# A change to a kernel

A Trainium2 kernel in Tile for eight cores. Each change is traced through the code before it is run; then its result is given, and at the end why.

## The inputs

From the reference program:

~~~python
D_MODEL = 1024
BATCH = 1
SEQ = 1024
DEPTH = 1
GRID_W = 64
N_HEADS = 8
HEAD_DIM = 64
ATTN_W = N_HEADS * HEAD_DIM
NA_WIN_H = 8
NA_WIN_W = 16
SSM_W = 512
SSM_GROUP = 16
SSM_GROUPS = SSM_W // SSM_GROUP
SSM_STATE = 64
N_DIR = 2
DT_MIN = 1e-3
DT_MAX = 1e-1
LAMBDA_RE_MAX = -1e-4
N_BRANCH = 2
IN_COLS = 3 * ATTN_W + SSM_W + N_BRANCH * D_MODEL
D_FF = 2816
PLE_DIM = 256
RMS_EPS = 1e-6
kernel_name = "hybrid_natten_s5_macaron_block"
~~~

The reference program's inputs, by name, type and shape, before any split over the cores:

~~~text
x: bfloat16 [1, 1024, 1024]
p: bfloat16 [1, 1, 1024, 256]
ffn1_norm: bfloat16 [1, 1024]
ffn1_w_gate: bfloat16 [1, 1024, 2816]
ffn1_w_up: bfloat16 [1, 1024, 2816]
ffn1_w_down: bfloat16 [1, 2816, 1024]
mix_norm: bfloat16 [1, 1024]
w_in: bfloat16 [1, 1024, 4096]
na_rpb: bfloat16 [1, 8, 15, 31]
ssm_lam_re: bfloat16 [1, 2, 32, 64]
ssm_lam_im: bfloat16 [1, 2, 32, 64]
ssm_log_dt: bfloat16 [1, 2, 32]
ssm_b_re: bfloat16 [1, 2, 32, 64, 16]
ssm_b_im: bfloat16 [1, 2, 32, 64, 16]
ssm_c_re: bfloat16 [1, 2, 32, 16, 64]
ssm_c_im: bfloat16 [1, 2, 32, 16, 64]
ssm_d: bfloat16 [1, 512]
ssm_glu_w: bfloat16 [1, 512, 512]
ssm_glu_b: bfloat16 [1, 512]
w_attn_out: bfloat16 [1, 512, 1024]
w_ssm_out: bfloat16 [1, 512, 1024]
w_out: bfloat16 [1, 1024, 1024]
ffn2_norm: bfloat16 [1, 1024]
ffn2_w_gate: bfloat16 [1, 1024, 2816]
ffn2_w_up: bfloat16 [1, 1024, 2816]
ffn2_w_down: bfloat16 [1, 2816, 1024]
ple_norm: bfloat16 [1, 1024]
ple_w_gate: bfloat16 [1, 1024, 1024]
ple_w_proj: bfloat16 [1, 256, 1024]
final_norm: bfloat16 [1024]
~~~

## The kernel

This version passes the check below. Parts that the changes do not touch are left out, as marked.

~~~python
# ... lines 1 to 4 stand in the diff
    PhysicalAddress,
    get_dma_mask_from_physical,
    logical_to_physical_core_id,
)
BF = mybir.dt.bfloat16
FH = mybir.dt.float16
F32 = mybir.dt.float32
AF = mybir.ActivationFunctionType
# ... lines 13 to 17 left out
GROUPS = [list(range(8))]
NODE = 128
D = 1024
FT = 11
EPS = 1e-6
# ... lines 23 to 44 left out
def _constants():
    t = np.zeros((128, 512), np.float32)
    t[:, 0:128] = np.eye(128)
    for p in range(128):
        st = min(max(p % 64 - 8, 0), 48)
        t[p, 128:192] = -1e30
        t[p, 128 + st:128 + st + 16] = 0.0
# ... lines 52 to 58 stand in the diff
    def __init__(self, tc, ins, outs):
        self.tc, self.nc, self.ins, self.out = tc, tc.nc, ins, outs[0]
    def pair_send(self, dst, src):
        tc = self.tc
        with tc.collective(replica_groups=GROUPS, shared_outs=[dst], sems=1,
                           alternate_barrier_sems=True) as cc:
            for arm in tc.SwitchCoreId([ET.Pool], n=NODE):
                ps = arm.pa.phys
                peer = PhysicalAddress.from_phys(ps ^ 1)
                cc.remote_dma(
                    dst, src, remote_sem=cc.sems[0], pid=peer.pnc, routing_id=peer.rid,
# ... lines 70 to 89 stand in the diff
        ss = self.small.tile([128, 2], F32, name=f"ss_{name}")
        ms = self.small.tile([128, 2], F32, name=f"ms_{name}")
        for n in range(2):
            ns = slice(n * 512, n * 512 + 512)
            nc.scalar.activation(junk[:, ns], h[:, ns], AF.Square, accum_out=ss[:, n:n + 1], scale=1.0 / 32)
            if n == 0:
                nc.gpsimd.tensor_scalar(ms[:, 0:1], ss[:, 0:1], EPS, None, ALU.add)
        return ss, ms
# ... lines 98 to 106 stand in the diff
        r = self.rstd(sq or self.squares(h, name), name)
        hs = self.work.tile([128, D], FH, name="hs", tag="hs")
# ... lines 109 to 123 stand in the diff
            self.nc.tensor.matmul(ps[:], lhsT=self.ident, rhs=self.cons[:], start=True, stop=True)
    CHUNKS = ((0, 2), (2, 5), (5, 8), (8, 11))
    def load_gu(self, f, chunks, gate=None):
        nc = self.nc
        g = self.ins[f + "_w_gate"][0].rearrange("(k p) c -> p k c", p=128)
        u = self.ins[f + "_w_up"][0].rearrange("(k p) c -> p k c", p=128)
        gu = {}
        for a, b in chunks:
            n, off = (b - a) * 128, 4096 * a
            for j, src in ((0, g), (1, u)):
                t = self.arA.tile([128, 8, n], BF, name=f"{f}_{j}_{a}", offset=off + 16 * n * j)
                if gate is not None:
                    gate(t[:, 0, 0:1])
                nc.sync.dma_start(out=t[:], in_=src[:, :, a * 128:b * 128])
                for i in range(a, b):
                    gu[j, i] = t[:, :, (i - a) * 128:(i - a + 1) * 128]
        return gu
    def load_down(self, f, gate=None):
        nc = self.nc
        d = self.ins[f + "_w_down"][0].rearrange("(k p) c -> p k c", p=128)
        wd = self.arB.tile([128, FT, D], BF, name=f"{f}_d", offset=0)
# ... lines 145 to 148 left out
        return wd
    def ffn(self, gu, wd, xT, recv, own=None, hooks={}, tail=None):
        nc = self.nc
        hT = self.work.tile([128, FT, 2, 128], BF, name="hT", tag="hT")
        def project(ps, f, side):
            for j in range(2):
                o = ps[:, j, :].rearrange("p (s t) -> p s t", s=2)
                for k in range(8):
                    if side is None:
                        out, rhs = o, xT[:, :, k, :]
                    else:
                        out, rhs = o[:, side, :], xT[:, 1, k, :] if side else own[:, k, :]
                    nc.tensor.matmul(out, lhsT=gu[j, f][:, k, :], rhs=rhs, start=k == 0, stop=k == 7)
        def gate(ps, f):
            sil = self.work.tile([128, 256], F32, name="sil", tag="sil", bufs=2)
# ... lines 164 to 192 stand in the diff
                    tail()
        return ps
    def finish_ffn(self, ps, recv, res, name, after_recv=None):
        nc = self.nc
        xr = self.work.tile([128, D], F32, name="xr", tag="xr")
        nc.vector.scalar_tensor_tensor(xr[:], recv[:], 0.5, res, ALU.mult, ALU.add)
        if after_recv:
            after_recv(xr[:, 0:1])
        h = self.keep.tile([128, D], F32, name=name, tag="h", bufs=2)
        for n in range(2):
            ns = slice(n * 512, n * 512 + 512)
            nc.vector.scalar_tensor_tensor(h[:, ns], ps[:, ns], 0.5, xr[:, ns], ALU.mult, ALU.add)
        return h, self.squares(h, name)
    def ssm_load(self, eng):
        ins, sp = self.ins, self.ssm
# ... lines 208 to 211 left out
        eng.dma_start(out=ldt[:], in_=ins["ssm_log_dt"][0].rearrange("d g -> (d g)").partition_broadcast(128))
        self.ssm_raw = (lamraw, ldt)
    def ssm_load2(self, eng):
        ins, sp = self.ins, self.ssm
# ... lines 216 to 221 left out
        dn = sp.tile([4, 16], BF, name="dn")
        eng.dma_start(out=dn[:], in_=ins["ssm_d"][0].rearrange("(g i) -> g i", i=16))
# ... lines 224 to 227 left out
    def reduce_angle(self, a, shape, out=None):
        V, T = self.nc.vector, self.tmp
# ... lines 230 to 239 left out
    def ssm_prepare(self):
        nc, keep, sp, T = self.nc, self.keep, self.ssm, self.tmp
        V, G, idb = nc.vector, nc.gpsimd, self.ident
        self.n_tmp = 0
        lamraw, ldt, craw, bnat, dn = self.ssm_raw
# ... lines 245 to 258 left out
        mag, mag8 = T(), T()
        nc.scalar.activation(mag[:], ld[:], AF.Exp)
        nc.scalar.activation(mag8[:], ld[:], AF.Exp, scale=8.0)
        r1 = self.reduce_angle(ang, (128, 8))
        th8 = T()
        V.tensor_scalar(th8[:], r1[:], 8.0, None, ALU.mult)
        r8 = self.reduce_angle(th8, (128, 8))
        yield
        sin, sh = T(), T()
# ... lines 268 to 273 stand in the diff
        sh2, cos = T(), T()
        V.tensor_tensor(sh2[:], sh[:], sh[:], ALU.mult)
        V.tensor_scalar(cos[:], sh2[:], -2.0, 1.0, ALU.mult, ALU.add)
        V.tensor_tensor(P[:, 0, 1, :], cos[:], mag[:], ALU.mult)
        V.tensor_tensor(P[:, 1, 1, :], sin[:], mag[:], ALU.mult)
        def cmul(dst_re, dst_im, ar, ai, br, bi, shape):
# ... lines 280 to 284 left out
            V.tensor_tensor(dst_re, t1[:], t2[:], ALU.subtract)
            V.tensor_tensor(dst_im, t3[:], t4[:], ALU.add)
        for m in (1, 2, 4):
            sl, lo = slice(m + 1, 2 * m + 1), slice(1, m + 1)
            bc = lambda q: P[:, q, m, :].unsqueeze(1).to_broadcast([128, m, 8])
# ... lines 290 to 297 stand in the diff
        tb = self.ps_t.tile([128, 16, 8], BF, name="tpb", tag="tp")
        bv = bnat[:].rearrange("r j (p i) -> r i j p", i=16)
        for i in range(16):
            for j in range(2):
                nc.tensor.transpose(tb[j * 64:j * 64 + 64, i, :], bv[:, i, j, :], idb[0:8, 0:8])
        tcx = self.ps_t.tile([128, 8, 128], BF, name="tpc", tag="tp")
        nc.tensor.transpose(tcx[:, 0, :], fl(craw[:]), idb)
        nc.tensor.transpose(tcx[:, 1, 0:4], fl(d8[:]), idb[0:4, 0:4])
        Y1, Y1b = sp.tile([128, 8, 16], F32, name="Y1"), sp.tile([128, 8, 16], BF, name="Y1b")
        V.tensor_copy(Y1[:], tb[:].rearrange("p i d -> p d i"))
        V.tensor_copy(Y1b[:], Y1[:])
        cT, dcol = sp.tile([128, 128], BF, name="cT"), sp.tile([128, 4], F32, name="dcol")
# ... lines 310 to 314 left out
        V.tensor_tensor(l2[:], l2[:], l2b[:], ALU.add)
        V.reciprocal(inv[:], l2[:])
        pm1, limn, cr, ci = T(), T(), T(), T()
        V.tensor_scalar(pm1[:], P[:, 0, 1, :], -1.0, None, ALU.add)
        V.tensor_scalar(limn[:], lim, -1.0, None, ALU.mult)
        cmul(cr[:], ci[:], pm1[:], P[:, 1, 1, :], lre[:], limn[:], (128, 8))
# ... lines 321 to 329 stand in the diff
        X1 = sp.tile([128, 8, 16], F32, name="X1")
        X2 = sp.tile([128, 8, 16], F32, name="X2")
        Y2 = sp.tile([128, 8, 16], F32, name="Y2")
        V.tensor_scalar(fl(X1[:]), cT[:], self.sgn_pm[:], None, ALU.mult)
        V.tensor_scalar(fl(X2[:]), sw[:, 0, :], -1.0, None, ALU.mult)
        V.tensor_scalar(fl(Y2[:]), sw[:, 1, :], self.sgn_mp[:], None, ALU.mult)
        b16 = lambda t: t.unsqueeze(2).to_broadcast([128, 8, 16])
# ... lines 337 to 339 left out
            V.tensor_tensor(t2[:], b[:], b16(cb[:]), ALU.mult)
            V.tensor_tensor(o[:], t1[:], t2[:], op)
            return o
        BB1 = lin(Y1, cr, Y2, ci, ALU.add)
# ... lines 344 to 351 stand in the diff
        CL2 = sp.tile([128, 8, 9, 16], BF, name="CL2")
        VB = sp.tile([128, 8, 8, 16], BF, name="VB")
        def combine(eng, w1, w2, A, B, d, n):
            ds_, full = slice(d * 4, d * 4 + 4), [128, 4, n, 16]
            for wi, X, q in ((w1, A, 0), (w2, B, 1)):
                eng.tensor_tensor(wi[:, :, 0:n], X[:, ds_].unsqueeze(2).to_broadcast(full),
                                  Pk(q, d, n).unsqueeze(3).to_broadcast(full), ALU.mult)
        def vb(d):
            combine(G, w[2], w[3], BB1, BB2, d, 8)
# ... lines 361 to 364 left out
            G.tensor_tensor(o, a, b, ALU.add)
# ... lines 366 to 411 left out
        VM = keep.tile([128, 8, 128], BF, name="VM")
        VMS = keep.tile([128, 8, 128], BF, name="VMS")
# ... lines 414 to 424 left out
    def run(self):
        tc, nc, ins = self.tc, self.nc, self.ins
        from contextlib import ExitStack
        with ExitStack() as st:
            pool = lambda name, bufs=1, **kw: st.enter_context(tc.tile_pool(name=name, bufs=bufs, **kw))
            self.keep = keep = pool("keep")
            self.small = small = pool("small")
            self.work = work = pool("work")
            self.arW = arW = pool("arW")
            self.arA, self.arB = arA, arB = pool("arA"), pool("arB")
            PS = bass.MemoryType.PSUM
            self.ps_a = ps_a = pool("psa", 2, space=PS)
            self.ps_b = ps_b = pool("psb", 2, space=PS)
            self.ps_t = ps_t = pool("pst", 2, space=PS)
            st.enter_context(tc.manual_schedule(engines={ET.PE, ET.DVE, ET.Activation, ET.SP}))
            ssm_pool = tc.tile_pool(name="ssm", bufs=1)
# ... lines 441 to 452 stand in the diff
                nk = 4 if i == 4 else 8
                G.dma_start(out=graw[8 * i:8 * i + nk, :], in_=ins[n][0].rearrange("(k p) -> k p", p=128))
                if i == 0:
                    self.ssm_load(G)
            self.ssm_load2(nc.sync)
            rpb = work.tile([15, 31], BF, name="rpb")
            nc.sync.dma_start(out=rpb[:], in_=ins["na_rpb"][0][0])
            pt = work.tile([128, 256], BF, name="pt")
            nc.sync.dma_start(out=pt[:], in_=ins["p"][0][0])
            gu1 |= self.load_gu("ffn1", self.CHUNKS[1:])
            wd1 = self.load_down("ffn1")
            win = ins["w_in"][0].rearrange("(k p) c -> p k c", p=128)
            wq = arW.tile([128, 8, 4, 64], BF, name="wq", offset=32768)
            for j, base in enumerate((0, 512, 1536, 1024)):
                nc.sync.dma_start(out=wq[:, :, j, :], in_=win[:, :, bass.ds(pid * 64 + base, 64)])
            wgt = [arW.tile([128, 8, 512], BF, name=f"wgt{n}", offset=8192 * n) for n in range(4)]
            def load_gates(ns):
                for n in ns:
                    nc.sync.dma_start(out=wgt[n][:], in_=win[:, :, 2048 + n * 512:2048 + (n + 1) * 512])
            load_gates((0, 1))
            self.ident = idb = cons[:, 0:128]
            self.identh = idh = keep.tile([128, 128], FH, name="identh")
            V.tensor_copy(idh[:], idb)
            self.mhalf = small.tile([128, 1], F32, name="mhalf")
            V.memset(self.mhalf[:], -0.5)
            self.sgn_pm = small.tile([128, 1], F32, name="sgn_pm")
            self.sgn_mp = small.tile([128, 1], F32, name="sgn_mp")
            for t, s in ((self.sgn_pm, 1.0), (self.sgn_mp, -1.0)):
                V.memset(t[0:64], s)
# ... lines 482 to 488 stand in the diff
            V.tensor_copy(gains[:], tgn[:])
            g1, gm, g2, gp = (gains[:, 8 * i:8 * i + 8] for i in range(4))
            hglub = keep.tile([128, 4], F32, name="hglub")
            V.tensor_scalar(hglub[:], gains[:, 32:36], 0.5, None, ALU.mult)
# ... lines 493 to 498 stand in the diff
            def bias_table():
                tr = ps_t.tile([31, 16], BF, name="trpb", tag="tp")
                P_.transpose(tr[:, 0:15], rpb[:], idb[0:15, 0:15])
                rpbT = work.tile([31, 15], BF, name="rpbT", tag="rpbT")
                V.tensor_copy(rpbT[:], tr[:, 0:15])
                return rpbT
            def bias_table2(rpbT):
                tb = ps_b.tile([128, 64, 16], F32, name="tbias", tag="b")
                for kc in range(64):
                    P_.matmul(tb[:, kc, 0:15], lhsT=cons[0:31, 192 + 63 - kc:192 + 191 - kc],
                              rhs=rpbT[:], start=True, stop=True)
                for hp, d0 in ((slice(0, 64), 0), (slice(64, 128), 1)):
                    mk = cons[hp, 128:192].unsqueeze(1).to_broadcast([64, 15, 64])
# ... lines 512 to 517 left out
            step = lambda: next(prep)
# ... lines 519 to 521 left out
            recv1 = keep.tile([128, D], BF, name="recv1", tag="recv")
            ps = self.ffn(gu1, wd1, xT, recv1, hooks=hooks, tail=lambda: bias_table2(box[0]))
            step()
            dst = wgt[2]
            def after_recv(t):
                A.copy(wgt[2][:, 0, 0:1], t)
                load_gates((2, 3))
            h1, sq1 = self.finish_ffn(ps, recv1, xo[:, 0, :], "h1", after_recv)
            uT = work.tile([128, 8, 128], FH, name="uT", tag="uT")
            self.norm_T(h1[:], gm, uT, "m", sq1)
# ... lines 532 to 581 stand in the diff
            va = keep.tile([128, 8, 64], FH, name="va")
            geo, live = {}, {}
            for b in range(8):
                rs = min(max(2 * b - 4, 0), 8)
                geo[b] = (2 <= b <= 5, rs, 7 + rs - 2 * b)
            def scores(b):
                inner, rs, dr0 = geo[b]
                nk = 576 if inner else 512
                bias = fl(BT[:]) if inner else fl(TE[:])[:, dr0 * 64:dr0 * 64 + 512]
                S = ps_b.tile([128, D], F32, name="S", tag="b")
                for lo, hi in ((0, 512), (512, nk)):
                    if lo < hi:
                        P_.matmul(S[:, lo:hi], lhsT=qT[0:64, b * 128:(b + 1) * 128],
                                  rhs=kT[:, rs * 64 + lo:rs * 64 + hi], start=True, stop=False)
                        P_.matmul(S[:, lo:hi], lhsT=idb, rhs=bias[:, lo:hi], start=False, stop=True)
                mx = small.tile([128, 1], F32, name="mx", bufs=3)
                V.tensor_reduce(mx[:], S[:, 0:nk], AX.X, ALU.max, negate=True)
                P = arW.tile([128, 576], FH, name=f"P{b}", offset=16384 + 1152 * (b % 2))
                sm = small.tile([128, 1], F32, name="sm", bufs=3)
                A.activation(P[:, 0:nk], S[:, 0:nk], AF.Exp, bias=mx[:], accum_out=sm[:])
                live[b] = P, sm
            def flip_p(b):
                inner = geo[b][0]
                P, sm = live[b]
                tp = ps_t.tile([128, 5, 128], FH, name="tpP", tag="tp")
                for j in range(4):
                    P_.transpose(tp[:, j, :], P[:, j * 128:(j + 1) * 128], idh[:])
# ... lines 609 to 615 stand in the diff
                live[b] = PT, rc
            def values(b):
                inner, rs, _ = geo[b]
                PT, rc = live[b]
                O = ps_a.tile([128, 64], F32, name="O", tag="a")
                for j in range(4):
                    P_.matmul(O[:], lhsT=PT[:, j, :], rhs=va[:, rs // 2 + j, :], start=j == 0,
                              stop=j == 3 and not inner)
                if inner:
                    P_.matmul(O[:], lhsT=PT[0:64, 4, :], rhs=va[0:64, rs // 2 + 4, :],
                              start=False, stop=True)
                V.tensor_scalar(att[:, b, :], O[:], rc[:], None, ALU.mult)
            def transpose_v():
                tv = ps_t.tile([128, 8, 64], FH, name="tpv2", tag="tp")
                for j in range(8):
                    P_.transpose(tv[:, j, :], vT[64:128, j * 128:(j + 1) * 128], idh[64:128, 64:128])
                V.tensor_copy(va[:], tv[:])
            Ur = keep.tile([128, 4, 128], BF, name="Ur")
            vin = [arW.tile([128, 8, 128], F32, name="vin0", offset=25408),
# ... lines 635 to 655 stand in the diff
                    yo = fl(Y[:, g])
                    P_.matmul(yo, lhsT=U[:, g, :], rhs=TZ[:, g, :], start=True, stop=False)
                    for X, CM in ((XX[0], CM1), (XX[1], CM2)):
                        P_.matmul(yo, lhsT=X[:, g, 0:128], rhs=CM[:, g], start=False, stop=False)
                        P_.matmul(yo, lhsT=X[:, 4 + g, 1:129], rhs=CM[:, 4 + g], start=False,
                                  stop=X is XX[1])
                return Y
# ... lines 663 to 707 stand in the diff
                               alternate_barrier_sems=True) as cc:
                ny = cc.remote_dma_broadcast_einops(yr[:], gy[:], remote_sem=cc.sems[0],
                                                    rearrange="R (S c) t e -> S (c t) R e")
                na = cc.remote_dma_broadcast_einops(attr[:], att[:], remote_sem=cc.sems[1],
                                                    rearrange="R P S F -> S P R F")
                cc.wait_inc(cc.sems[0], ny, acquire=[yr[:]])
                cc.wait_inc(cc.sems[1], na, acquire=[attr[:]])
            four = work.tile([128, 4, 4, 128], BF, name="four", tag="hT")
            aT, yT, hy, y2 = (four[:, i] for i in range(4))
            tY = ps_t.tile([128, 4, 128], BF, name="tY", tag="tp")
            for k in range(4):
                P_.transpose(tY[:, k, :], fl(yr[:])[:, k * 128:(k + 1) * 128], idb)
            V.tensor_copy(yT, tY[:])
            A.mul(hy, tY[:], 0.5)
            tA = ps_t.tile([128, 4, 128], BF, name="tA", tag="tp")
            for k in range(4):
                P_.transpose(tA[:, k, :], fl(attr[:])[:, k * 128:(k + 1) * 128], idb)
# ... lines 725 to 731 stand in the diff
                for k in range(4):
                    P_.matmul(glp[:, c, :], lhsT=wglu[:, k, c * 128:(c + 1) * 128], rhs=yT[:, k, :],
                              start=k == 0, stop=k == 3)
            for c in range(4):
                A.activation(zt[:, c, :], glp[:, c, :], AF.Tanh, bias=hglub[:, c:c + 1], scale=0.5)
            V.scalar_tensor_tensor(fl(y2), fl(zt[:]), 1.0, fl(hy), ALU.add, ALU.mult)
            pa = ps_b.tile([128, 8, 128], F32, name="pa", tag="b")
            pb = ps_b.tile([128, 8, 128], F32, name="pb", tag="b")
            for src_, w, pp in ((aT, wao, pa), (y2, wso, pb)):
                for c in range(8):
                    for k in range(4):
                        P_.matmul(pp[:, c, :], lhsT=w[:, k, c * 128:(c + 1) * 128], rhs=src_[:, k, :],
                                  start=k == 0, stop=k == 3)
            ma = work.tile([128, 8, 128], BF, name="ma", tag="hs")
# ... lines 746 to 756 left out
            for ks in (range(0, 4), range(4, 8)):
                for n in range(2):
                    ns = slice(n * 512, n * 512 + 512)
                    for k in ks:
                        P_.matmul(po[:, ns], lhsT=mT[:, k, :], rhs=wout[:, k, ns], start=k == 0, stop=k == 7)
            for n in range(2):
                ns = slice(n * 512, n * 512 + 512)
# ... lines 764 to 770 left out
            wd2 = self.load_down("ffn2", lambda ap: G.tensor_copy(ap, x2T[:, 1, 0, 0:1]))
            wpg = arW.tile([128, 8, D], BF, name="wpg", offset=0)
# ... lines 773 to 777 left out
            fng = keep.tile([128, D], BF, name="fng", tag="TE")
            nc.sync.dma_start(out=fng[:], in_=ins["final_norm"][:].partition_broadcast(128))
            recv2 = keep.tile([128, D], BF, name="recv2", tag="recv")
            pT = work.tile([128, 2, 128], BF, name="pT")
            def token_p():
                tpp = ps_t.tile([128, 2, 128], BF, name="tpp", tag="tp")
                for k in range(2):
                    P_.transpose(tpp[:, k, :], pt[:, k * 128:(k + 1) * 128], idb)
                A.copy(pT[:], tpp[:])
            ps = self.ffn(gu2, wd2, x2T, recv2, own=x2o, hooks={5: token_p})
            pp = ps_b.tile([128, D], F32, name="pproj", tag="b")
            for n in range(2):
                ns = slice(n * 512, n * 512 + 512)
                for k in range(2):
                    P_.matmul(pp[:, ns], lhsT=pT[:, k, :], rhs=wpp[:, k, ns], start=k == 0, stop=k == 1)
            h3, sq3 = self.finish_ffn(ps, recv2, h2[:], "h3")
            uP = work.tile([128, 8, 128], FH, name="uP", tag="uT")
# ... lines 795 to 816 stand in the diff
~~~

## The check

Each version is built for the chip and then run in the instruction-level simulator with its race detector on. The run must end, and the outputs must be finite and agree with the reference within bounds. A version can fail by a data race, a semaphore race, a deadlock, NaN or inf, wrong values, a read of memory that it has not written, or a refusal by the build. The simulator fills memory that was never written with NaN and refuses most reads of bytes that still belong to an earlier tile. Tile gives a tile its slot at its first write; tiles of one tag take their slots in the order in which the code first writes them, while other ready work may be reordered; a deadlock over slots is found when the kernel is built.

## Change 1, to the kernel above

~~~diff
--- before.py
+++ after.py
@@ -1,4 +1,5 @@
 import math
+import ml_dtypes
 import numpy as np
 from concourse import bass, mybir
 from concourse.libnrt import (
@@ -52,7 +53,7 @@
     for j in range(31):
         t[j, 192 + 78 - j] = t[j, 192 + 142 - j] = 1.0
     t[:, 384:512] = np.arange(128)
-    return t
+    return t.astype(ml_dtypes.bfloat16)
 def fl(t):
     return t.rearrange("p a b -> p (a b)")
 class K:
@@ -70,20 +71,26 @@
                     dma_engine_mask=get_dma_mask_from_physical(ps, ps ^ 1),
                 )
             cc.wait_inc(cc.sems[0], 16, acquire=[dst])
-    def root_gather(self, every, mine):
-        tc = self.tc
-        with tc.collective(replica_groups=GROUPS, shared_outs=[every[:]], sems=1,
+    def gather_out(self, mine, pid):
+        tc, nc = self.tc, self.nc
+        parts = ((0, 2), (2, 4), (4, 6), (6, 8))
+        got = [self.arA.tile([128, b - a, D], BF, name=f"got{a}", offset=2048 * a) for a, b in parts]
+        with tc.collective(replica_groups=GROUPS, shared_outs=[t[:] for t in got], sems=4,
                            alternate_barrier_sems=True) as cc:
             for arm in tc.SwitchCoreId([ET.Pool], n=NODE):
                 r = arm.logical % 8
                 phys = [logical_to_physical_core_id(arm.logical - r + i) for i in range(8)]
+                mask = [get_dma_mask_from_physical(p, phys[0]) for p in phys]
                 root = PhysicalAddress.from_phys(phys[0])
-                cc.remote_dma(every[:, r, :], mine[:], remote_sem=cc.sems[0], pid=root.pnc,
-                              routing_id=root.rid,
-                              dma_engine_mask=get_dma_mask_from_physical(phys[r], phys[0]))
+                cc.remote_dma(got[r // 2][:, r % 2, :], mine[:], remote_sem=cc.sems[r // 2], pid=root.pnc,
+                              routing_id=root.rid, dma_engine_mask=mask[r])
                 if r == 0:
-                    inc = sum(get_dma_mask_from_physical(p, phys[0]).bit_count() for p in phys)
-                    cc.wait_inc(cc.sems[0], inc, acquire=[every[:]])
+                    for i, (a, b) in enumerate(parts):
+                        cc.wait_inc(cc.sems[i], sum(m.bit_count() for m in mask[a:b]), acquire=[got[i][:]])
+        o = self.out[0].rearrange("(r p) f -> p r f", r=8)
+        with tc.If(pid == 0):
+            for i, (a, b) in enumerate(parts):
+                (nc.sync, nc.scalar)[i % 2].dma_start(out=o[:, a:b], in_=got[i][:])
     def squares(self, h, name):
         nc = self.nc
         junk = self.work.tile([128, D], BF, name="junk", tag="junk")
@@ -98,9 +105,8 @@
     def rstd(self, s, name):
         nc = self.nc
         ss, ms = s
-        nc.gpsimd.tensor_scalar(ms[:, 1:2], ss[:, 1:2], ms[:, 0:1], None, ALU.add)
         r = self.small.tile([128, 1], F32, name=f"rstd_{name}")
-        nc.gpsimd.tensor_tensor(r[:], ms[:, 1:2], self.mhalf[:], ALU.pow)
+        nc.gpsimd.scalar_tensor_tensor(r[:], ss[:, 1:2], ms[:, 0:1], self.mhalf[:], ALU.add, ALU.pow)
         return r
     def norm_T(self, h, gain, dst3, name, sq=None):
         nc = self.nc
@@ -109,15 +115,14 @@
         for n in range(2):
             ns = slice(n * 512, n * 512 + 512)
             nc.vector.tensor_scalar(hs[:, ns], h[:, ns], r[:], None, ALU.mult)
-        tp = self.ps_t.tile([128, 8, 128], FH, name="tp", tag="tp")
+        cut = 5
+        tp = [self.ps_t.tile([128, 8, 128], FH, name=f"tp{i}", tag="tp") for i in range(2)]
         for k in range(8):
-            nc.tensor.transpose(tp[:, k, :], hs[:, k * 128:(k + 1) * 128], self.identh[:])
-        nc.vector.tensor_tensor(dst3[:, 0:4, :], tp[:, 0:4, :],
-                                gain[:, 0:4].unsqueeze(2).to_broadcast([128, 4, 128]), ALU.mult)
-        for k in (4, 5):
-            nc.scalar.activation(dst3[:, k, :], tp[:, k, :], AF.Copy, scale=gain[:, k:k + 1])
-        nc.vector.tensor_tensor(dst3[:, 6:8, :], tp[:, 6:8, :],
-                                gain[:, 6:8].unsqueeze(2).to_broadcast([128, 2, 128]), ALU.mult)
+            nc.tensor.transpose(tp[k >= cut][:, k, :], hs[:, k * 128:(k + 1) * 128], self.identh[:])
+        nc.vector.tensor_tensor(dst3[:, 0:cut, :], tp[0][:, 0:cut, :],
+                                gain[:, 0:cut].unsqueeze(2).to_broadcast([128, cut, 128]), ALU.mult)
+        for k in range(cut, 8):
+            nc.scalar.activation(dst3[:, k, :], tp[1][:, k, :], AF.Copy, scale=gain[:, k:k + 1])
     def warm(self, n):
         ps = self.ps_a.tile([128, 512], F32, name="warm", tag="a")
         for _ in range(n):
@@ -164,29 +169,35 @@
             nc.scalar.activation(sil[:], ps[:, 0, :], AF.Silu)
             nc.vector.tensor_tensor(hT[:, f].rearrange("p a b -> p (a b)"), sil[:], ps[:, 1, :],
                                     ALU.mult)
-        new = lambda: self.ps_a.tile([128, 2, 256], F32, name="gu", tag="a")
-        early = [(f, new()) for f in range(0 if own is None else 2)]
+        def new(f):
+            pool, tag = ((self.ps_a, "a"), (self.ps_b, "b"))[f // 2 % 2]
+            return pool.tile([128, 2, 256], F32, name="gu", tag=tag)
+        early = [(f, new(f)) for f in range(0 if own is None else 2)]
         for side in range(2):
             for f, ps in early:
                 project(ps, f, side)
         for f, ps in early:
             gate(ps, f)
         for f in range(len(early), FT):
-            ps = new()
+            ps = new(f)
             project(ps, f, None)
             gate(ps, f)
             if f in hooks:
                 hooks[f]()
         send = self.work.tile([128, D], BF, name="send", tag="send")
         for side in (1, 0):
-            ps = self.ps_b.tile([128, D], F32, name="dn", tag="b")
-            for n in range(2):
+            if side == 1:
+                halves = [self.ps_a.tile([128, 512], F32, name="dn", tag="a")[:] for _ in range(2)]
+            else:
+                ps = self.ps_b.tile([128, D], F32, name="dno", tag="b")
+                halves = [ps[:, 0:512], ps[:, 512:1024]]
+            for n, o in enumerate(halves):
                 ns = slice(n * 512, n * 512 + 512)
                 for f in range(FT):
-                    nc.tensor.matmul(ps[:, ns], lhsT=hT[:, f, side, :], rhs=wd[:, f, ns],
+                    nc.tensor.matmul(o, lhsT=hT[:, f, side, :], rhs=wd[:, f, ns],
                                      start=f == 0, stop=f == FT - 1)
                 if side == 1:
-                    (nc.scalar.copy, nc.vector.tensor_copy)[n](send[:, ns], ps[:, ns])
+                    (nc.scalar.copy, nc.vector.tensor_copy)[n](send[:, ns], o)
             if side == 1:
                 self.pair_send(recv[:], send[:])
                 if tail:
@@ -268,6 +279,9 @@
         nc.scalar.activation(sin[:], r1[:], AF.Sin)
         nc.scalar.activation(sh[:], r1[:], AF.Sin, scale=0.5)
         yield
+        swap = sp.tile([128, 2, 64], BF, name="swapm")
+        V.tensor_copy(swap[:, 0, :], idb[:, 64:128])
+        V.tensor_copy(swap[:, 1, :], idb[:, 0:64])
         P = T((128, 2, 9, 8))
         V.memset(P[:, 0, 0, :], 1.0)
         V.memset(P[:, 1, 0, :], 0.0)
@@ -290,8 +304,8 @@
             cmul(P[:, 0, sl, :], P[:, 1, sl, :], P[:, 0, lo, :], P[:, 1, lo, :], bc(0), bc(1),
                  (128, m, 8))
         A8 = keep.tile([128, 8, 128], F32, name="A8")
-        G.tensor_copy(A8[:], mag8[:].unsqueeze(2).to_broadcast([128, 8, 128]))
-        G.memset(A8[:, :, 0:1], 0.0)
+        nc.scalar.copy(A8[:], mag8[:].unsqueeze(2).to_broadcast([128, 8, 128]))
+        V.memset(A8[:, :, 0:1], 0.0)
         yield
         d8 = sp.tile([4, 8, 16], BF, name="d8")
         V.tensor_copy(d8[:], dn[:].unsqueeze(1).to_broadcast([4, 8, 16]))
@@ -321,9 +335,6 @@
         V.tensor_tensor(cr[:], cr[:], inv[:], ALU.mult)
         V.tensor_tensor(ci[:], ci[:], inv[:], ALU.mult)
         yield
-        swap = sp.tile([128, 2, 64], BF, name="swapm")
-        V.tensor_copy(swap[:, 0, :], idb[:, 64:128])
-        V.tensor_copy(swap[:, 1, :], idb[:, 0:64])
         sw = self.ps_b.tile([128, 2, 128], F32, name="sw", tag="b")
         nc.tensor.matmul(sw[:, 0, :], lhsT=fl(swap[:]), rhs=cT[:], start=True, stop=True)
         nc.tensor.matmul(sw[:, 1, :], lhsT=fl(swap[:]), rhs=fl(Y1b[:]), start=True, stop=True)
@@ -344,8 +355,8 @@
         yield
         BB2 = lin(Y2, cr, Y1, ci, ALU.subtract)
         Z = sp.tile([128, 8, 240], BF, name="Z")
-        G.memset(Z[:], 0.0)
-        G.tensor_copy(Z[:, :, 112:128], BB1[:])
+        V.memset(Z[:], 0.0)
+        V.tensor_copy(Z[:, :, 112:128], BB1[:])
         Pk = lambda q, d, n: P[:, q].rearrange("p k d -> p d k")[:, d * 4:d * 4 + 4, 0:n]
         w = [sp.tile([128, 4, 9, 16], F32, name=f"w{i}") for i in range(4)]
         CL1 = sp.tile([128, 8, 9, 16], BF, name="CL1")
@@ -441,12 +452,12 @@
             self.ssm = ssm_pool.__enter__()
             P_, V, A, G = nc.tensor, nc.vector, nc.scalar, nc.gpsimd
             self.cons = cons = keep.tile([128, 512], BF, name="cons")
-            G.dma_start(out=cons[:], in_=nc.inline_tensor(_constants(), name="c_all")[:])
+            A.dma_start(out=cons[:], in_=nc.inline_tensor(_constants(), name="c_all")[:])
             pid = nc.partition_id()
             own_ = (pid % 2) * 128
             xo = keep.tile([128, 2, D], BF, name="xo", tag="xo")
-            A.dma_start(out=xo[:, 0, :], in_=ins["x"][0][bass.ds(own_, 128), :])
-            A.dma_start(out=xo[:, 1, :], in_=ins["x"][0][bass.ds(128 - own_, 128), :])
+            nc.sync.dma_start(out=xo[:, 0, :], in_=ins["x"][0][bass.ds(own_, 128), :])
+            nc.sync.dma_start(out=xo[:, 1, :], in_=ins["x"][0][bass.ds(128 - own_, 128), :])
             gu1 = self.load_gu("ffn1", self.CHUNKS[:1])
             graw = work.tile([36, 128], BF, name="graw")
             for i, n in enumerate(("ffn1_norm", "mix_norm", "ffn2_norm", "ple_norm", "ssm_glu_b")):
@@ -482,7 +493,6 @@
                 V.memset(t[64:128], -s)
             sqx = [self.squares(xo[:, s, :], f"x{s}") for s in range(2)]
             prep = self.ssm_prepare()
-            next(prep)
             tgn = ps_t.tile([128, 36], BF, name="tgain", tag="tp")
             P_.transpose(tgn[:], graw[:], idb[0:36, 0:36])
             gains = keep.tile([128, 36], F32, name="gains")
@@ -493,6 +503,7 @@
             xT = work.tile([128, 2, 8, 128], FH, name="xT", tag="xT")
             for s in range(2):
                 self.norm_T(xo[:, s, :], g1, xT[:, s], f"x{s}", sqx[s])
+            next(prep)
             next(prep)
             TE = keep.tile([128, 16, 64], BF, name="TE", tag="TE")
             BT = keep.tile([128, 9, 64], BF, name="BT")
@@ -532,50 +543,59 @@
             step()
             ssm_pool.__exit__(None, None, None)
             late = st.enter_context(tc.tile_pool(name="late", bufs=1, reuse_waits="tile"))
-            uall = arB.tile([128, 8, 8, 128], FH, name="uall", offset=0)
-            with tc.collective(replica_groups=GROUPS, shared_outs=[uall[:]], sems=1,
+            uall = [arB.tile([128, 8, 4, 128], FH, name=f"uall{i}", offset=8192 * i) for i in range(2)]
+            with tc.collective(replica_groups=GROUPS, shared_outs=[u[:] for u in uall], sems=2,
                                alternate_barrier_sems=True) as cc:
-                n = cc.remote_dma_broadcast_einops(
-                    uall[:].rearrange("p r k t -> p r (k t)"), fl(uT[:]),
-                    remote_sem=cc.sems[0], repeat="R p f -> S p R f")
-                cc.wait_inc(cc.sems[0], n, acquire=[uall[:]])
+                ns_ = [cc.remote_dma_broadcast_einops(
+                    uall[i][:].rearrange("p r k t -> p r (k t)"), fl(uT[:, 4 * i:4 * i + 4]),
+                    remote_sem=cc.sems[i], repeat="R p f -> S p R f") for i in range(2)]
+                for i in range(2):
+                    cc.wait_inc(cc.sems[i], ns_[i], acquire=[uall[i][:]])
             tg = work.tile([128, 16, 128], BF, name="tg", tag="xT")
-            def gates(n):
+            def gates(n, lo=0, hi=4):
                 ps = ps_a.tile([128, 4, 128], F32, name="gps", tag="a")
-                for c in range(4):
+                for c in range(lo, hi):
                     for k in range(8):
                         P_.matmul(ps[:, c, :], lhsT=wgt[n][:, k, c * 128:(c + 1) * 128], rhs=uT[:, k, :],
                                   start=k == 0, stop=k == 7)
-                A.activation(tg[:, 4 * n:4 * n + 4, :], ps[:], AF.Tanh, scale=0.5)
-            for n in range(4):
-                gates(n)
+                A.activation(tg[:, 4 * n + lo:4 * n + hi, :], ps[:, lo:hi], AF.Tanh, scale=0.5)
+            gates(2)
+            gates(3)
             qT = arB.tile([128, 1024], FH, name="qv", offset=16384)
             vT = qT
             kT = arB.tile([64, 1024], FH, name="kT", offset=18432)
             sP = arB.tile([64, 8, 128], BF, name="sP", offset=20480)
             U = keep.tile([128, 4, 128], BF, name="U")
-            def project(j, n):
-                ns = slice(n * 512, n * 512 + 512)
-                ps = ps_a.tile([128, 512], F32, name="qps", tag="a")
-                for k in range(8):
-                    P_.matmul(ps[:], lhsT=wq[:, k, 2 * j:2 * j + 2, :], rhs=uall[:, 4 * n:4 * n + 4, k, :],
-                              start=k == 0, stop=k == 7)
-                if j == 0:
-                    A.mul(qT[0:64, ns], ps[0:64, :], 0.125)
-                    V.tensor_copy(kT[:, ns], ps[64:128, :])
-                else:
-                    V.tensor_copy(sP[:, :, n * 64:(n + 1) * 64],
-                                  ps[0:64, :].rearrange("p (c t) -> p t c", t=8))
-                    A.copy(vT[64:128, ns], ps[64:128, :])
+            def gate_u(ap):
+                G.tensor_copy(ap, uall[1][:, 0, 0, 0:1])
+            def load_k(name, kt, cols, tag, gate):
+                t = late.tile([128, kt, cols], BF, name=name, tag=tag)
+                gate(t[:, 0, 0:1])
+                nc.sync.dma_start(out=t[:], in_=ins[name][0].rearrange("(k p) c -> p k c", p=128))
+                return t
+            wglu = load_k("ssm_glu_w", 4, 512, "wglu", gate_u)
+            wao = load_k("w_attn_out", 4, D, "wao", gate_u)
+            pj = [ps_b.tile([128, 2, 512], F32, name=f"pj{j}", tag="b") for j in range(2)]
+            def project(j, half):
+                for n in range(2):
+                    for k in range(4 * half, 4 * half + 4):
+                        P_.matmul(pj[j][:, n, :], lhsT=wq[:, k, 2 * j:2 * j + 2, :],
+                                  rhs=uall[half][:, 4 * n:4 * n + 4, k % 4, :],
+                                  start=k == 0, stop=k == 7)
             project(1, 0)
+            project(0, 0)
             project(1, 1)
+            V.tensor_copy(sP[:].rearrange("p t (n c) -> p n t c", n=2),
+                          pj[1][0:64].rearrange("p n (c t) -> p n t c", t=8))
             sd = nc.dram_tensor("s_scratch", [64, 1024], BF)
             nc.sync.dma_start(out=sd[:], in_=fl(sP[:]))
             sdv = sd[:].rearrange("(g i) (t c) -> t i g c", i=16, t=8)
             for t in range(8):
-                nc.sync.dma_start(out=U[t * 16:(t + 1) * 16], in_=sdv[t])
-            project(0, 0)
+                (nc.sync, G)[t % 2].dma_start(out=U[t * 16:(t + 1) * 16], in_=sdv[t])
+            A.copy(vT[64:128, :].rearrange("p (n t) -> p n t", n=2), pj[1][64:128])
             project(0, 1)
+            A.mul(qT[0:64, :].rearrange("p (n t) -> p n t", n=2), pj[0][0:64], 0.125)
+            V.tensor_copy(kT[:].rearrange("p (n t) -> p n t", n=2), pj[0][64:128])
             CM1, CM2, TZ, VM, VMS, CS, A8 = self.ssm_m
             att = late.tile([128, 8, 64], BF, name="att")
             gy = late.tile([128, 8, 64], BF, name="gy")
@@ -609,7 +629,7 @@
                 PT = arW.tile([128, 5, 128], FH, name=f"PT{b}", offset=18688 + 1280 * (b % 2))
                 if inner:
                     P_.transpose(tp[0:64, 4, :], P[:, 512:576], idh[:])
-                    V.tensor_copy(PT[0:64, 4, :], tp[0:64, 4, :])
+                    A.copy(PT[0:64, 4, :], tp[0:64, 4, :])
                 A.copy(PT[:, 0:4, :], tp[:, 0:4, :])
                 rc = small.tile([128, 1], F32, name="rc", bufs=3)
                 V.reciprocal(rc[:], sm[:])
@@ -635,21 +655,26 @@
                    work.tile([128, 8, 128], F32, name="vin1", tag="xr")]
             XX = [arW.tile([128, 8, 129], BF, name=f"XX{i}", offset=21248 + 2080 * i) for i in range(2)]
             zz = work.tile([128, 8, 128], F32, name="zz", tag="hT")
-            def state_inputs(i, h):
-                Vp = ps_a.tile([128, 4, 128], F32, name=f"V{i}{h}", tag="a")
-                for g in range(4):
-                    P_.matmul(Vp[:, g, :], lhsT=(VM, VMS)[i][:, 4 * h + g, :], rhs=(U, Ur)[h][:, g, :],
-                              start=True, stop=True)
+            for q in range(2):
+                G.memset(XX[q][:, 0:4, 0:1], 0.0)
+                G.memset(XX[q][:, 4:8, 128:129], 0.0)
+            def state_inputs(h):
                 hs = slice(4 * h, 4 * h + 4)
-                V.tensor_tensor(vin[i][:, hs], Vp[:], CS[:, i, hs], ALU.mult)
-            def scan():
-                V.tensor_tensor(vin[0][:], vin[0][:], vin[1][:], ALU.add)
-                V.tensor_tensor_scan(fl(zz[:]), fl(A8[:]), fl(vin[0][:]), 0.0, ALU.mult, ALU.add)
-                for q, X, eng in ((0, XX[0], V), (1, XX[1], G)):
-                    G.memset(X[:, 0:4, 0:1], 0.0)
-                    G.memset(X[:, 4:8, 128:129], 0.0)
-                    eng.tensor_tensor(X[:, 0:4, 1:129], zz[:, 0:4], CS[:, q, 0:4], ALU.mult)
-                    eng.tensor_tensor(X[:, 4:8, 0:128][:, :, ::-1], zz[:, 4:8], CS[:, q, 4:8], ALU.mult)
+                for i in range(2):
+                    Vp = ps_a.tile([128, 4, 128], F32, name=f"V{i}{h}", tag="a")
+                    for g in range(4):
+                        P_.matmul(Vp[:, g, :], lhsT=(VM, VMS)[i][:, 4 * h + g, :],
+                                  rhs=(U, Ur)[h][:, g, :], start=True, stop=True)
+                    V.tensor_tensor(vin[i][:, hs], Vp[:], CS[:, i, hs], ALU.mult)
+                G.tensor_tensor(vin[0][:, hs], vin[0][:, hs], vin[1][:, hs], ALU.add)
+            def scan(h):
+                hs = slice(4 * h, 4 * h + 4)
+                V.tensor_tensor_scan(fl(zz[:, hs]), fl(A8[:, hs]), fl(vin[0][:, hs]), 0.0, ALU.mult, ALU.add)
+            def unrotate(h):
+                hs = slice(4 * h, 4 * h + 4)
+                for q, eng in ((0, V), (1, G)):
+                    o = XX[q][:, 0:4, 1:129] if h == 0 else XX[q][:, 4:8, 0:128][:, :, ::-1]
+                    eng.tensor_tensor(o, zz[:, hs], CS[:, q, hs], ALU.mult)
             def ssm_out():
                 Y = ps_a.tile([128, 4, 8, 16], F32, name="Y", tag="a")
                 for g in range(4):
@@ -663,45 +688,31 @@
             scores(0)
             transpose_v()
             scores(1)
-            flip_p(0)
-            scores(2)
-            values(0)
             G.tensor_copy(Ur[:], U[:, :, ::-1])
-            def load_k(name, kt, cols, tag):
-                t = late.tile([128, kt, cols], BF, name=name, tag=tag)
-                G.tensor_copy(t[:, 0, 0:1], Ur[:, 0, 0:1])
-                nc.sync.dma_start(out=t[:], in_=ins[name][0].rearrange("(k p) c -> p k c", p=128))
-                return t
-            wglu = load_k("ssm_glu_w", 4, 512, "wglu")
-            wao = load_k("w_attn_out", 4, D, "wao")
-            wso = load_k("w_ssm_out", 4, D, "wso")
-            wout = load_k("w_out", 8, D, "wout")
-            flip_p(1)
-            scores(3)
-            values(1)
-            state_inputs(0, 0)
-            state_inputs(1, 0)
-            flip_p(2)
-            scores(4)
-            values(2)
-            state_inputs(0, 1)
-            state_inputs(1, 1)
-            flip_p(3)
-            scores(5)
-            scan()
-            values(3)
-            flip_p(4)
-            scores(6)
-            values(4)
-            flip_p(5)
-            scores(7)
-            values(5)
-            flip_p(6)
-            Y = ssm_out()
-            values(6)
-            A.activation(gy[:].rearrange("p t (g o) -> p g t o", g=4), Y[:], AF.Gelu_apprx_tanh)
-            flip_p(7)
-            values(7)
+            def gate_s(ap):
+                G.tensor_copy(ap, Ur[:, 0, 0:1])
+            wso = load_k("w_ssm_out", 4, D, "wso", gate_s)
+            wout = load_k("w_out", 8, D, "wout", gate_s)
+            gu2 = self.load_gu("ffn2", self.CHUNKS[:2])
+            extra = {
+                0: lambda: (gates(0, 0, 2), self.warm(1)),
+                1: lambda: (gates(0, 2, 4), state_inputs(0)),
+                2: lambda: (gates(1, 0, 2), state_inputs(1)),
+                3: lambda: (scan(0), gates(1, 2, 4)),
+                4: lambda: (scan(1), unrotate(0), self.warm(2)),
+                5: lambda: (unrotate(1), self.warm(2)),
+                6: lambda: self.warm(2),
+                7: lambda: None,
+            }
+            for b in range(8):
+                flip_p(b)
+                if b < 6:
+                    scores(b + 2)
+                if b == 7:
+                    Y = ssm_out()
+                    A.activation(gy[:].rearrange("p t (g o) -> p g t o", g=4), Y[:], AF.Gelu_apprx_tanh)
+                extra[b]()
+                values(b)
             attr = arB.tile([128, 8, 64], BF, name="attr", offset=20480)
             yr = arB.tile([128, 8, 64], BF, name="yr", offset=21504)
             with tc.collective(replica_groups=GROUPS, shared_outs=[yr[:], attr[:]], sems=2,
@@ -725,7 +736,7 @@
             V.tensor_copy(aT, tA[:])
             def gate_dma(ap):
                 G.tensor_copy(ap, aT[:, 0, 0:1])
-            gu2 = self.load_gu("ffn2", self.CHUNKS, gate_dma)
+            gu2 |= self.load_gu("ffn2", self.CHUNKS[2:], gate_dma)
             zt = work.tile([128, 4, 128], F32, name="zt", tag="junk")
             glp = ps_a.tile([128, 4, 128], F32, name="gl", tag="a")
             for c in range(4):
@@ -795,22 +806,29 @@
             self.norm_T(h3[:], gp, uP, "ple", sq3)
             sg = keep.tile([128, D], F32, name="sg", tag="xo")
             h4 = keep.tile([128, D], F32, name="h4", tag="h", bufs=2)
-            pg = ps_b.tile([128, D], F32, name="pgate", tag="b")
-            for n in range(2):
-                ns = slice(n * 512, n * 512 + 512)
+            hg = work.tile([128, D], F32, name="hg", tag="xr")
+            junk = work.tile([128, D], BF, name="junk4", tag="junk")
+            ss = small.tile([128, 4], F32, name="ss4")
+            parts = ((0, 512), (512, 768), (768, 1024))
+            for i, (lo, hi) in enumerate(parts):
+                ns = slice(lo, hi)
+                pg = (ps_a, ps_a, ps_b)[i].tile([128, hi - lo], F32, name=f"pgate{i}", tag="aab"[i])
                 for k in range(8):
-                    P_.matmul(pg[:, ns], lhsT=uP[:, k, :], rhs=wpg[:, k, ns], start=k == 0, stop=k == 7)
-                A.activation(sg[:, ns], pg[:, ns], AF.Tanh, scale=0.5)
+                    P_.matmul(pg[:], lhsT=uP[:, k, :], rhs=wpg[:, k, ns], start=k == 0, stop=k == 7)
+                A.activation(sg[:, ns], pg[:], AF.Tanh, scale=0.5)
                 V.scalar_tensor_tensor(sg[:, ns], sg[:, ns], 1.0, pp[:, ns], ALU.add, ALU.mult)
                 V.scalar_tensor_tensor(h4[:, ns], sg[:, ns], 0.5, h3[:, ns], ALU.mult, ALU.add)
-            r = self.rstd(self.squares(h4, "fin"), "fin")
+                A.activation(junk[:, ns], h4[:, ns], AF.Square, accum_out=ss[:, i:i + 1], scale=1.0 / 32)
+                (G if i == 0 else V).tensor_tensor(hg[:, ns], h4[:, ns], fng[:, ns], ALU.mult)
+                if i == 0:
+                    G.tensor_scalar(ss[:, 3:4], ss[:, 0:1], EPS, None, ALU.add)
+                elif i == 1:
+                    G.tensor_scalar(ss[:, 3:4], ss[:, 1:2], ss[:, 3:4], None, ALU.add)
+            r = small.tile([128, 1], F32, name="rfin")
+            G.scalar_tensor_tensor(r[:], ss[:, 2:3], ss[:, 3:4], self.mhalf[:], ALU.add, ALU.pow)
             of = work.tile([128, D], BF, name="of", tag="hs")
-            V.scalar_tensor_tensor(of[:], h4[:], r[:], fng[:], ALU.mult, ALU.mult)
-            every = arA.tile([128, 8, D], BF, name="every", offset=0)
-            self.root_gather(every, of)
-            o = self.out[0].rearrange("(r p) f -> p r f", r=8)
-            with tc.If(pid == 0):
-                nc.sync.dma_start(out=o[:, 0:4], in_=every[:, 0:4])
-                nc.scalar.dma_start(out=o[:, 4:8], in_=every[:, 4:8])
+            V.tensor_scalar(of[:, 0:640], hg[:, 0:640], r[:], None, ALU.mult)
+            A.mul(of[:, 640:1024], hg[:, 640:1024], r[:])
+            self.gather_out(of, pid)
 def kernel(tc, ins, outs):
     K(tc, ins, outs).run()
~~~

### Trace

1. The hunks, in order.
 - `_constants` returns bf16; the `cons` load moves from Pool to ACT, the `xo` loads from ACT to SP.
 - `gather_out`: four `got` tiles in `arA`, four semaphores.
 - `rstd`: one Pool `scalar_tensor_tensor`.
 - `norm_T`: two "tp" tiles, cut at 5.
 - `ffn`: `gu` tiles alternate tags "a" and "b"; the side 1 halves are two "a" tiles.
 - `ssm_prepare`: `swap` earlier; `A8` fill on ACT and DVE; `Z` on DVE; the first `next(prep)` moves later.
 - `uall` in two tiles with two semaphores; `gates(n, lo, hi)`; `pj` accumulators in "b"; `U` loads on two queues; weight loads earlier.
 - `PT` tail on ACT; `state_inputs`/`scan`/`unrotate` by half; the attention loop; `gu2` in two parts; the final norm in three parts.

2. Constants. HWDGE cannot cast, so does the ACT load convert? `t.astype(ml_dtypes.bfloat16)` makes the source match the BF tile, so no cast remains. `np.arange(128)` is exact in bf16, and so are 0 and 1; -1e30 only masks. `xo` was already loaded on an HWDGE queue, so its dtype matches. SP already takes `pid * 64 + base` as a dynamic slice in the `wq` load.

3. `rstd`: `(ss[:,1] + ms[:,0]) pow mhalf`, where `ms[:,0]` holds `ss0 + EPS` from `squares`. `mhalf` is set by `V.memset` before the first `squares`. The unused `ms[:,1]` is read nowhere printed. All operands are F32 in SBUF, which Pool may reach, and `pow` ran on Pool before. The Trainium skill does not say whether Pool takes this two-op form; that stays a small build risk.

4. `norm_T`. `tp[k >= cut]`: k=0..4 go to tile 0, k=5..7 to tile 1. The reads are `tp[0][:, 0:5]` and `tp[1][:, k]` for k=5,6,7, so exactly the written columns. Each tile is 8·128·2 = 2048 bytes, one bank, and "tp" has two slots. Could another live "tp" tile hold a slot? Among the printed tiles, `tgn` does not: it is drained by `V.tensor_copy(gains[:], tgn[:])` before the first call; nor does the pair of the previous call, which is read within that call; the lines left out may hold another.

5. `ffn` slots. f=0,1 use "a"; 2,3 "b"; 4,5 "a"; 6,7 "b"; 8,9 "a"; 10 "b". Each is drained by `gate` before the next trip. In ffn2 `early` holds f=0,1, both "a", filling both slots; their gates precede f=2. Side 1 takes two "a" slots, freed by gates 8 and 9. `tail` takes a "b" for `tbias`, then `dno` takes "b". With `dno` held after return, the second "b" slot is still left. `ps` is assigned only on side 0, the last trip, so `return ps` is the own half. Each 512-column half is one bank with one open group.

6. `ssm_prepare`. One `next` is removed and one added, and no yield is added, so the section count matches. The first section's results are consumed only by later sections in the printed lines; its inner lines are left out. `swap` is written before the yield preceding P and read by the `sw` matmuls later in the same generator. `A8`: the ACT copy, then `V.memset(A8[:, :, 0:1], 0.0)`, both writes to one tile, ordered by Tile.

7. `uall`. 8·4·128·2 = 8192 bytes each, at 0 and 8192; `qT` starts at 16384. `rhs=uall[half][:, 4*n:4*n+4, k % 4, :]`: k=0 reads chunk 0 of tile 0, k=5 chunk 1 of tile 1, k=7 chunk 3. Each tile has its own semaphore and `acquire`.

8. Do the interleaved `pj` groups clear each other? `pj[j][:, n, :]` is 512 fp32, exactly one bank, so four groups sit in four banks. The `first_mm` clear covers only its own bank, as the Trainium skill's PSUM page says. Start falls at k=0 in half 0, stop at k=7 in half 1. `sP[t, n*64+c]` receives token n·512 + 8c + t, the old mapping. The ACT and DVE reads of one `pj` tile are serialized by bank tracking.

9. The `U` loads alternate SP and Pool queues. Does the move to a second queue lose an order behind the `sd` store? Even two DMAs on one queue are not ordered by the queue, per the Trainium skill's DMA page, so the order must come from a tracked dependency on `sd`; a dependency of that kind waits on the store's semaphore from Pool as well. Destinations are disjoint 16-partition blocks.

10. `arW` overlaps. `P0` starts at 16384, `PT` spans 18688 to 21248, `XX` 21248 to 25392, `vin0` 25408 to 29504: all inside `wgt[2]` and `wgt[3]` (16384 to 32768). The deferred gates read `wgt[0]` and `wgt[1]`, 0 to 16384, untouched until `wpg`. `gates(2)` and `gates(3)` come first, so the early `G.memset(XX...)` waits only on finished uses. `tg` columns: 8–15 first, then 0–1, 2–3, 4–5, 6–7; all 16 are filled before mixing.

11. Attention loop. Trip 0: flip, scores(2), `gates(0,0,2)`, warm, values(0). Trip 3: scan(0) after state_inputs(0) in trip 1. Trip 5: unrotate(1) after scan(1) in trip 4. Trip 7: `Y` and then O(7) use the two "a" slots, `Y` read by the Gelu. scores(b+2) needs S(b)'s slot, freed by exp(b), traced earlier. Every slot waits on an earlier traced access, so no cycle appears. `A8` zeroes column 0 of each row, so a scan split at row 4 restarts identically. The `XX` edge columns are the two memsets. `Ur` is written before state_inputs(1).

12. `load_k` and `gu2`. `gate_u` reads `uall[1]` after its acquire; the DMA then overwrites the gated cell, a tracked write. The `gu2` chunks cover 0 to 20480 of `arA`; the `gu1` tiles there finished in ffn1. The dictionary is completed by `gu2 |=`.

13. Final norm. "b" holds `pproj`; `pgate2` takes the slot of `dno`, drained by `finish_ffn`. `pgate0` and `pgate1` are the two "a" slots. `ss3` = ss0+EPS, then +ss1, then +ss2 in `r`. Columns 0–512, 512–768, 768–1024 cover `hg`; `of` splits at 640. `A.mul` with a per-partition operand fits ACT's [128,1] scale. Pool's `hg` product uses SBUF only.

14. `gather_out`. `got` spans 4096 bytes each at 0, 4096, 8192, 12288. Core r=5 writes `got[2][:,1]` with semaphore 2; the root waits mask[4]+mask[5] on it. Each semaphore has two senders and one wait for their full sum, so no partial total passes. Stores follow the acquires inside `If(pid == 0)`.

15. Nothing printed fails. The riskiest new access is the four-group `pj` accumulation across two halves, closed by `pj[j][:, n, :]` being a bank of its own. Residual risk: the Pool `scalar_tensor_tensor` at build, and the Pool-queue read of `sd`. The forecast is a pass.

Verdict before the run: it passes the check (chance of passing: 82 in 100).

### Result

The version was refused by the build.

~~~text
ValueError: I-223: Engine Pool is invalid for TensorScalarPtr instruction. Must be DVE. A scalar_tensor_tensor runs only on the Vector engine (DVE), and the compiler refuses the program. Use nc.vector.scalar_tensor_tensor
~~~

## Trying a fix

Steps 3 and 15 already named this fault. The message gives no line number; its "Engine Pool is invalid for TensorScalarPtr" fits `nc.gpsimd.scalar_tensor_tensor` in `rstd` and its twin `G.scalar_tensor_tensor` for `rfin`. A repair needs forms that Pool takes; both sites get the `tensor_scalar` and `tensor_tensor` pair that passed before.

~~~diff
--- before.py
+++ after.py
@@ -107,5 +107,6 @@
         ss, ms = s
         r = self.small.tile([128, 1], F32, name=f"rstd_{name}")
-        nc.gpsimd.scalar_tensor_tensor(r[:], ss[:, 1:2], ms[:, 0:1], self.mhalf[:], ALU.add, ALU.pow)
+        nc.gpsimd.tensor_scalar(ms[:, 1:2], ss[:, 1:2], ms[:, 0:1], None, ALU.add)
+        nc.gpsimd.tensor_tensor(r[:], ms[:, 1:2], self.mhalf[:], ALU.pow)
         return r
     def norm_T(self, h, gain, dst3, name, sq=None):
@@ -826,5 +827,6 @@
                     G.tensor_scalar(ss[:, 3:4], ss[:, 1:2], ss[:, 3:4], None, ALU.add)
             r = small.tile([128, 1], F32, name="rfin")
-            G.scalar_tensor_tensor(r[:], ss[:, 2:3], ss[:, 3:4], self.mhalf[:], ALU.add, ALU.pow)
+            G.tensor_scalar(ss[:, 3:4], ss[:, 2:3], ss[:, 3:4], None, ALU.add)
+            G.tensor_tensor(r[:], ss[:, 3:4], self.mhalf[:], ALU.pow)
             of = work.tile([128, D], BF, name="of", tag="hs")
             V.tensor_scalar(of[:, 0:640], hg[:, 0:640], r[:], None, ALU.mult)
~~~

No printed `scalar_tensor_tensor` stays on Pool, and both replacement forms ran there in the passing kernel. `ms[:, 1:2]` is still allocated, and the in-place sum in `ss[:, 3:4]` has the form of the line for `i == 1`, so no space is added. The refusal came before any simulation, so a slot deadlock, a race or a second refusal in the rest of this large change may still show. A pass is likelier than not. Chance of passing: 73 in 100.

The patched version passed the check.

The run confirms that the two Pool calls were all that the build objected to, and that the rest of change 1 passes; the patched version was not run on a chip. The patch cures the fault for the check and adds no ordering beyond the sum that `ALU.pow` needs. It gives up the one-instruction form at both sites. Neither hunk was tested alone.

## Why change 1 failed

The deciding rule comes from the message: a `scalar_tensor_tensor` is accepted on DVE only, whatever ALU operations it carries. Before the change the kernel was protected because `rstd` used `tensor_scalar` for the add and `tensor_tensor` for the pow on Pool, and the final norm went through `rstd` too. The message does not say which of the two fused calls it met; either breaks the rule.

On a chip. The build refuses this version, so no program exists and nothing reaches a chip.

The trace in hindsight. Step 3 went wrong in its weighing. It treated the fused form as a small build risk and leaned on "`pow` ran on Pool before", which concerned `tensor_tensor`, a different instruction. Step 15 named the right residual risk but weighed it too low, and its "Nothing printed fails" was false, since both printed calls break the rule.

The printed code gave a warning: every other `scalar_tensor_tensor` printed is on `nc.vector` or `V`, while Pool's printed arithmetic uses `tensor_scalar` and `tensor_tensor`. That is a hint, not proof; the message states the rule.

Step 13 passed over the second call, treating the last addition as just "then +ss2 in `r`", and of the Pool instructions checked only the `hg` product for legality.

Step 6 also misplaced one line: it says that `swap` "is written before the yield preceding P", but the diff writes it after that yield and directly before `P = T((128, 2, 9, 8))`. Its conclusion stands, because the `sw` matmuls still come later in the generator.

Step 9 left the order on `sd` conditional, and step 15 kept it as a residual risk. The patch does not touch those loads, and the patched version passed with the race detector on.

To carry over. When a change puts a new instruction on Pool, by fusing others or by moving one there, check that the instruction itself is allowed on Pool: `scalar_tensor_tensor` must be on DVE, even where Pool already ran the same ALU operation through `tensor_tensor`.
